# Graph message passing: projected source features summed by destination node

A Trainium2 kernel in Tile, and a series of changes to it. Each change is traced through the code, then its result is given.

The kernel rewrites the gather, matmul and scatter-add as a 512 by 512 edge-count matrix multiplied by `features @ w`. Edges lie on 128 partitions in 514 columns (two of them spare) cut into `CHUNKS`; ScalarE and VectorE turn each chunk into FP8 one-hot words `so` and `do`, and `count` accumulates their products in the one PSUM bank of `cpack_ps`, eight 3-bit counts to a packed value. Meanwhile TensorE transposes the fp16 features into `ft_sb` and projects them into `fw_sb`. At the end `convert` and `fields` unpack the counts, `product` multiplies them by `fw_sb`, `deliver` stores four quarters of the output, and a sum over all counts sends the kernel into `general_path` if it is not `E`. Tile derives the semaphores from reads and writes of tiles; the rotating tiles are the seven "ps" banks and the two-slot `ring` tiles.

## The reference

~~~python
import numpy as np
def setup_inputs():
    N, E, D = 512, 65536, 1024
    return {
        "features": np.random.randn(N, D).astype(np.float32),
        "src": np.random.randint(0, N, size=(E,)).astype(np.int64),
        "dst": np.random.randint(0, N, size=(E,)).astype(np.int64),
        "w": np.random.randn(D, D).astype(np.float32),
    }
def reference(features, src, dst, w):
    N, D = features.shape
    src_feat = features[src]
    msg = src_feat @ w
    out = np.zeros((N, D), dtype=np.float32)
    np.add.at(out, dst, msg)
    return out.astype(np.float32)
import numpy as _np_drawn
_drawn = setup_inputs
def setup_inputs():
    _np_drawn.random.seed(125018694)
    return _drawn()
~~~

## The kernel

This version passes the check below.

~~~python
from contextlib import ExitStack
import concourse.bass as bass
import concourse.tile as tile
from concourse import bass_utils, mybir
from concourse._compat import with_exitstack
FP = mybir.dt.float32
FPH = mybir.dt.float16
BF = mybir.dt.bfloat16
I32 = mybir.dt.int32
U32 = mybir.dt.uint32
I16 = mybir.dt.int16
U8 = mybir.dt.uint8
F8 = mybir.dt.float8e5
ALU = mybir.AluOpType
ACTF = mybir.ActivationFunctionType
P = 128
N_NODES = 512
D = 1024
E = 65536
NCOLS = E // P
XCOLS = NCOLS + 2
CHUNKS = [40, 64, 112, 104, 88, 66, 40]
FIRST = 2
CMAX = max(CHUNKS)
LANES = 8
WORD_BITS = (0x1F3 << 9) | 0x1DF
@with_exitstack
def kernel_body(
    ctx: ExitStack,
    tc: tile.TileContext,
    features: bass.AP,
    src: bass.AP,
    dst: bass.AP,
    w: bass.AP,
    out: bass.AP,
):
    nc = tc.nc
    N, Dm = features.shape
    E_ = src.shape[0]
    assert (N, Dm, E_) == (N_NODES, D, E), (N, Dm, E_)
    NS = N // P
    ND = Dm // P
    assert sum(CHUNKS) == XCOLS
    sb = ctx.enter_context(tc.tile_pool(name="mp_sb", bufs=1))
    psum = ctx.enter_context(tc.tile_pool(name="mp_psum", bufs=7, space=bass.MemoryType.PSUM))
    psum1 = ctx.enter_context(tc.tile_pool(name="mp_psum1", bufs=1, space=bass.MemoryType.PSUM))
    ring_ctx = tc.tile_pool(name="mp_ring", bufs=2)
    ring = ring_ctx.__enter__()
    ctx.enter_context(tc.manual_schedule())
    vec, act, pe, pool = nc.vector, nc.scalar, nc.tensor, nc.gpsimd
    src_raw = sb.tile([P, XCOLS, 2], I32, name="src_raw")
    dst_raw = sb.tile([P, XCOLS, 2], I32, name="dst_raw")
    src_v = src.rearrange("(p j) -> p j", p=P).bitcast(I32).rearrange("p (j t) -> p j t", t=2)
    dst_v = dst.rearrange("(p j) -> p j", p=P).bitcast(I32).rearrange("p (j t) -> p j t", t=2)
    starts = [sum(CHUNKS[:t]) for t in range(len(CHUNKS))]
    ca = starts[FIRST]
    nc.sync.dma_start(src_raw[:, 0:ca, :], src_v[:, 0:ca, :])
    act.dma_start(dst_raw[:, 0:ca, :], dst_v[:, 0:ca, :])
    ident = sb.tile([P, P], FPH, name="ident")
    pool.memset(ident[:], 1.0)
    pool.affine_select(ident[:], ident[:], pattern=[[-1, P]], compare_op=ALU.is_equal,
                       fill=0.0, base=0, channel_multiplier=1)
    ones = sb.tile([P, ca], I32, name="ones")
    top = sb.tile([P, 1], FP, name="top")
    blank = sb.tile([P, 512], FPH, name="blank")
    pool.memset(ones[:], 1)
    pool.memset(top[:], 158.0 * 8388608.0)
    pool.memset(src_raw[:, NCOLS:XCOLS, :], -1)
    pool.memset(dst_raw[:, NCOLS:XCOLS, :], 0)
    vec.memset(blank[:], 0.0)
    f_sb = sb.tile([P, NS, D], FPH, name="f_sb")
    f_v = features.rearrange("(a i j) d -> i a j d", a=32, i=NS, j=4)
    for i in range(NS):
        pool.dma_start(f_sb[:, i, :], f_v[i])
    w_sb = sb.tile([P, ND, D], FPH, name="w_sb")
    w_v = w.rearrange("(m p) d -> p m d", p=P)
    pool.dma_start(w_sb[:, 0:4, 0:512], w_v[:, 0:4, 0:512])
    pool.dma_start(src_raw[:, ca:NCOLS, :], src_v[:, ca:, :])
    pool.dma_start(dst_raw[:, ca:NCOLS, :], dst_v[:, ca:, :])
    pool.dma_start(w_sb[:, 4:8, 0:512], w_v[:, 4:8, 0:512])
    pool.dma_start(w_sb[:, :, 512:D], w_v[:, :, 512:D])
    u_t = sb.tile([P, XCOLS], I32, name="u_t")
    sh_t = sb.tile([P, XCOLS], I32, name="sh_t")
    e_t = sb.tile([P, XCOLS], I32, name="e_t")
    v_t = sb.tile([P, XCOLS], I32, name="v_t")
    vs_t = sb.tile([P, XCOLS], I32, name="vs_t")
    vd_t = sb.tile([P, ca], I32, name="vd_t")
    wi_t = sb.tile([P, XCOLS], I32, name="wi_t")
    dl_t = sb.tile([P, ca], I32, name="dl_t")
    kx_t = sb.tile([P, XCOLS, 4], I32, name="kx_t")
    lx_t = sb.tile([P, ca, 4], I32, name="lx_t")
    dk_t = sb.tile([P, XCOLS], I32, name="dk_t")
    z_t = sb.tile([P, CMAX, 4], I32, name="z_t")
    far_t = sb.tile([P, CMAX, LANES], FP, name="far_t")
    bits_t = sb.tile([P, CMAX, LANES], I32, name="bits_t")
    pack_t = sb.tile([P, NCOLS], I32, name="pack_t")
    pair_t = sb.tile([P, NCOLS // 2], I32, name="pair_t")
    m_t = sb.tile([P, NCOLS // 2], I32, name="m_t")
    def codes(a, b):
        s, d = src_raw[:, a:b, 0], dst_raw[:, a:b, 0]
        vec.tensor_scalar(u_t[:, a:b], d, 1, 16, op0=ALU.logical_shift_right, op1=ALU.bitwise_and)
        vec.scalar_tensor_tensor(u_t[:, a:b], s, 12, u_t[:, a:b],
                                 op0=ALU.bitwise_and, op1=ALU.bitwise_or)
        act.activation(v_t[:, a:b], u_t[:, a:b], ACTF.Copy, bias=36.0, scale=3.0)
        vec.tensor_scalar(sh_t[:, a:b], s, 3, 3, op0=ALU.bitwise_and, op1=ALU.logical_shift_left)
        vec.tensor_scalar(e_t[:, a:b], d, 31 if b <= ca else 0x1DF, None, op0=ALU.bitwise_and)
    def values(a, b):
        if b <= ca:
            vec.tensor_tensor(vd_t[:, a:b], ones[:, a:b], e_t[:, a:b],
                              op=ALU.logical_shift_left)
        vec.tensor_tensor(vs_t[:, a:b], v_t[:, a:b], sh_t[:, a:b], op=ALU.logical_shift_left)
    def find_pairs(a, b):
        vec.scalar_tensor_tensor(pack_t[:, a:b], src_raw[:, a:b, 0], 9, dst_raw[:, a:b, 0],
                                 op0=ALU.logical_shift_left, op1=ALU.bitwise_or)
        act.activation(m_t[:, a // 2:b // 2], pack_t[:, a + 1:b:2], ACTF.Copy, bias=262144.0)
        pr = pair_t[:, a // 2:b // 2]
        vec.tensor_tensor(pr, pack_t[:, a:b:2], pack_t[:, a + 1:b:2], op=ALU.bitwise_xor)
        vec.tensor_scalar(pr, pr, WORD_BITS, None, op0=ALU.bitwise_and)
    def part_pairs(a, b):
        odd = vs_t[:, a + 1:b:2]
        vec.scalar_tensor_tensor(odd, pair_t[:, a // 2:b // 2], 0, odd,
                                 op0=ALU.not_equal, op1=ALU.mult)
    def take_out():
        mf = sb.tile([P, 1], FP, name="mf")
        mi = sb.tile([P, 1], I32, name="mi")
        vec.scalar_tensor_tensor(m_t[:], pair_t[:], 0, m_t[:], op0=ALU.is_equal, op1=ALU.mult,
                                 accum_out=mf[:])
        vec.tensor_copy(mi[:], mf[:])
        vec.tensor_scalar(src_raw[:, NCOLS:NCOLS + 1, 0], mi[:], 9, 512,
                          op0=ALU.logical_shift_right, op1=ALU.bitwise_xor)
        vec.tensor_scalar(dst_raw[:, NCOLS:NCOLS + 1, 0], mi[:], 511, None,
                          op0=ALU.bitwise_and)
    def lanes(to, key, x, k):
        act.activation(key, x, ACTF.Copy, bias=-(0.5 - 0.5 ** (k + 1)), scale=0.5 ** k)
        for l in range(0, LANES, 2):
            act.activation(to[:, :, l // 2], key, ACTF.Copy,
                           bias=-float(l + 65536 * (l + 1)), scale=65537.0)
    def s_lanes(a, b):
        lanes(kx_t[:, a:b], wi_t[:, a:b], src_raw[:, a:b, 0], 4)
    def d_lanes(a, b):
        lanes(lx_t[:, a:b], dl_t[:, a:b], dst_raw[:, a:b, 0], 6)
    def d_words(a, b):
        n = b - a
        act.activation(dk_t[:, a:b], e_t[:, a:b], ACTF.Copy, bias=-240.0)
        for l in range(0, LANES, 2):
            act.activation(z_t[:, :n, l // 2], dk_t[:, a:b], ACTF.Copy, scale=-65537.0,
                           bias=(64.0 * l + 31 - 240) * 65537 + 65536 * 65)
        act.activation(far_t[:, :n], z_t[:, :n].bitcast(I16), ACTF.Abs)
        act.activation(bits_t[:, :n], far_t[:, :n], ACTF.Relu, scale=-8388608.0, bias=top[:])
        xo = ring.tile([P, CMAX, LANES], I32, name="xo", tag="xo")
        act.activation(xo[:, :n].bitcast(U32), bits_t[:, :n].bitcast(FP), ACTF.Copy)
        return xo
    cpack_ps = psum1.tile([P, 256], FP, name="cpack_ps", padded_shape=[P, 512])
    def onehots(a, n, xo=None):
        b = a + n
        so = ring.tile([P, CMAX, 32], I32, name="so", tag="so")
        do = ring.tile([P, CMAX, 64], I32, name="do", tag="do")
        if xo is None:
            xo = ring.tile([P, CMAX, LANES], I32, name="xo", tag="xo")
            vec.scalar_tensor_tensor(
                xo[:, :n, :], lx_t[:, a:b].bitcast(I16), 0,
                vd_t[:, a:b].unsqueeze(2).broadcast_to([P, n, LANES]),
                op0=ALU.is_equal, op1=ALU.mult)
        kx = kx_t[:, a:b].bitcast(I16)
        vsb = vs_t[:, a:b].unsqueeze(2).broadcast_to([P, n, LANES])
        for p in range(32 // LANES):
            vec.scalar_tensor_tensor(
                so[:, :n, p * LANES:(p + 1) * LANES], kx, p * LANES, vsb,
                op0=ALU.is_equal, op1=ALU.mult)
        for k in range(8):
            o = do[:, :n, k * LANES:(k + 1) * LANES]
            if k <= 6:
                vec.tensor_scalar(o, xo[:, :n, :], 6 - k, 0x40404040,
                                  op0=ALU.logical_shift_left, op1=ALU.bitwise_and)
            else:
                vec.tensor_scalar(o, xo[:, :n, :], 1, 0x40404040,
                                  op0=ALU.logical_shift_right, op1=ALU.bitwise_and)
        return so, do
    def count(a, n, so, do):
        for c in range(0, n, 2):
            pe.matmul(
                cpack_ps[:],
                so[:, c:c + 2, :].bitcast(F8),
                do[:, c:c + 2, :].bitcast(F8),
                start=(a + c == 0),
                stop=(a + c == XCOLS - 2),
                perf_mode=mybir.MatmulPerfMode.DoubleRow,
                skip_group_check=True,
            )
    def idle(n):
        idle_ps = psum.tile([P, 512], FP, name="idle_ps", tag="ps")
        for _ in range(n):
            pe.matmul(idle_ps[:], blank[:, 0:P], blank[:], start=True, stop=True)
    ft_sb = sb.tile([P, ND, NS, P], FPH, name="ft_sb")
    fw_sb = sb.tile([P, NS, D], FPH, name="fw_sb")
    def transposes(i):
        t_ps = psum.tile([P, ND, P], FPH, name="t_ps", tag="ps")
        for m in range(ND):
            pe.transpose(t_ps[:, m, :], f_sb[:, i, m * P:(m + 1) * P], ident[:])
        act.copy(ft_sb[:, :, i, :], t_ps[:])
    p_ps = {}
    def project(h, groups, m0=0, m1=ND):
        if m0 == 0:
            for i in groups:
                p_ps[i] = psum.tile([P, 512], FP, name="p_ps", tag="ps")
        for m in range(m0, m1):
            for i in groups:
                pe.matmul(p_ps[i][:], ft_sb[:, m, i, :], w_sb[:, m, h * 512:(h + 1) * 512],
                          start=(m == 0), stop=(m == ND - 1))
        if m1 == ND:
            for i in groups:
                act.copy(fw_sb[:, i, h * 512:(h + 1) * 512], p_ps[i][:])
    c0 = CHUNKS[0]
    s_lanes(0, c0)
    d_lanes(0, c0)
    codes(0, ca)
    find_pairs(0, ca)
    values(0, ca)
    part_pairs(0, ca)
    s_lanes(c0, ca)
    d_lanes(c0, ca)
    idle(17)
    transposes(0)
    idle(4)
    transposes(1)
    idle(4)
    transposes(2)
    so, do = onehots(0, c0)
    count(0, c0, so, do)
    transposes(3)
    so, do = onehots(c0, ca - c0)
    spans = [(a, a + n) for a, n in zip(starts, CHUNKS)]
    s_lanes(*spans[2])
    find_pairs(ca, NCOLS)
    take_out()
    codes(ca, XCOLS)
    xos = {2: d_words(*spans[2])}
    s_lanes(*spans[3])
    values(ca, XCOLS)
    part_pairs(ca, NCOLS)
    project(0, range(NS), 0, 4)
    count(c0, ca - c0, so, do)
    project(0, range(NS), 4, ND)
    xos[3] = d_words(*spans[3])
    for i in range(NS):
        if i == 2:
            s_lanes(*spans[4])
        project(1, [i])
    s_lanes(spans[5][0], XCOLS)
    for t in range(FIRST, len(CHUNKS)):
        so, do = onehots(starts[t], CHUNKS[t], xos[t])
        if t + 2 < len(CHUNKS):
            xos[t + 2] = d_words(*spans[t + 2])
        count(starts[t], CHUNKS[t], so, do)
    idle(5)
    ring_ctx.__exit__(None, None, None)
    late = ctx.enter_context(tc.tile_pool(name="mp_late", bufs=1))
    cp_i = late.tile([P, 2, P], I32, name="cp_i")
    fld = late.tile([P, 4, NS, P], I32, name="fld")
    ct_sb = late.tile([P, 4, NS, P], FPH, name="ct_sb")
    accs = late.tile([P, 8], FP, name="accs")
    cp_v = cpack_ps.rearrange("p (b h lj) -> p h b lj", b=8, h=2)
    out_v = out.rearrange("(h l c r) d -> h c r l d", h=2, l=4, c=2)
    quarters = [(0, 0), (1, 0), (0, 1), (1, 1)]
    mx_i = late.tile([P, 1], I32, name="mx_i")
    s1 = late.tile([P, 1], FP, name="s1")
    one_f = late.tile([P, 1], FP, name="one_f")
    lost = late.tile([1, 1], I32, name="lost")
    junk = late.tile([P, NS * P], FPH, name="junk")
    o_ps = {}
    def convert(lh):
        vec.tensor_scalar(cp_i[:, lh].rearrange("p (b lj) -> p b lj", b=8), cp_v[:, lh],
                          32.0, None, op0=ALU.mult)
    def fields(q):
        jd, lh = quarters[q]
        for i in range(NS):
            vec.tensor_scalar(fld[:, q, i, :].rearrange("p (j b l) -> p j b l", j=4, b=8),
                              cp_i[:, lh].rearrange("p (b l j) -> p j b l", b=8, l=4),
                              3 * (i + 4 * jd), 7,
                              op0=ALU.logical_shift_right, op1=ALU.bitwise_and)
    def cast(q):
        act.activation(ct_sb[:, q], fld[:, q], ACTF.Copy, accum_out=accs[:, q:q + 1])
    def product(q, a, b):
        o_ps[q, a] = psum.tile([P, b - a], FP, name="o_ps", tag="ps", padded_shape=[P, 512])
        for i in range(NS):
            pe.matmul(o_ps[q, a][:], ct_sb[:, q, i, :], fw_sb[:, i, a:b],
                      start=(i == 0), stop=(i == NS - 1))
    def deliver(eng, q, a, b, queue=nc.sync):
        jd, lh = quarters[q]
        o = late.tile([P, b - a], FP, name=f"o{q}_{a}")
        (act.copy if eng is act else vec.tensor_copy)(o[:], o_ps[q, a][:])
        queue.dma_start(out_v[lh, jd][:, :, a:b], o[:])
    vec.memset(one_f[:], 1.0)
    convert(0)
    fields(0)
    for i in range(NS):
        act.copy(ct_sb[:, 0, i, :], fld[:, 0, i, :])
    product(0, 0, 512)
    product(0, 512, D)
    fields(1)
    cast(1)
    act.activation(junk[:], ct_sb[:, 0], ACTF.Copy, accum_out=accs[:, 0:1])
    product(1, 0, 512)
    product(1, 512, D)
    deliver(vec, 0, 0, 512)
    deliver(act, 0, 512, D)
    convert(1)
    fields(2)
    cast(2)
    product(2, 0, 512)
    product(2, 512, D)
    deliver(vec, 1, 0, 512)
    deliver(act, 1, 512, D)
    fields(3)
    cast(3)
    vec.tensor_reduce(mx_i[:], cp_i[:], axis=mybir.AxisListType.XY, op=ALU.max)
    vec.tensor_scalar(accs[:, 4:5], mx_i[:], float(1 << 24), -4194304.0,
                      op0=ALU.is_ge, op1=ALU.mult)
    deliver(vec, 2, 0, 512)
    vec.tensor_reduce(s1[:], accs[:, 0:5], axis=mybir.AxisListType.X, op=ALU.add)
    product(3, 0, 512)
    product(3, 512, 768)
    product(3, 768, D)
    deliver(act, 2, 512, D)
    deliver(vec, 3, 0, 512)
    deliver(act, 3, 512, 768, act)
    deliver(vec, 3, 768, D)
    sum_ps = psum.tile([1, 1], FP, name="sum_ps", tag="ps", padded_shape=[P, 512])
    pe.matmul(sum_ps[:], s1[:], one_f[:], start=True, stop=True)
    vec.tensor_scalar(lost[:], sum_ps[:], float(E), None, op0=ALU.not_equal)
    flag = nc.values_load(lost[0:1, 0:1], min_val=0, max_val=1)
    with tc.If(flag > 0):
        general_path(tc, psum, features, w, out, src_raw, dst_raw)
def general_path(tc, psum, features, w, out, src_raw, dst_raw):
    nc = tc.nc
    vec, pe = nc.vector, nc.tensor
    NS, ND = N_NODES // P, D // P
    with tc.tile_pool(name="gp_sb", bufs=1) as gp:
        f32 = gp.tile([P, NS, D], FP, name="gp_f")
        nc.gpsimd.dma_start(f32[:], features.rearrange("(i p) d -> p i d", p=P))
        w32 = gp.tile([P, ND, D], FP, name="gp_w")
        nc.gpsimd.dma_start(w32[:], w.rearrange("(m p) d -> p m d", p=P))
        iota = gp.tile([P, N_NODES], FP, name="gp_iota")
        row = gp.tile([P, 1], FP, name="gp_row")
        vec.memset(iota[:], 1.0)
        vec.memset(row[:], -1.0)
        vec.tensor_tensor_scan(iota[:], iota[:], iota[:], row[:], op0=ALU.mult, op1=ALU.add)
        ks = gp.tile([P, NCOLS], FP, name="gp_ks")
        kd = gp.tile([P, NCOLS], FP, name="gp_kd")
        vec.tensor_copy(ks[:], src_raw[:, 0:NCOLS, 0])
        vec.tensor_copy(kd[:], dst_raw[:, 0:NCOLS, 0])
        zero = gp.tile([P, N_NODES], BF, name="gp_zero")
        vec.memset(zero[:], 0.0)
        c_ps = [psum.tile([P, N_NODES], FP, name=f"gp_c{i}", tag="ps") for i in range(NS)]
        for i in range(NS):
            pe.matmul(c_ps[i][:], zero[:, 0:P], zero[:], start=True, stop=False,
                      skip_group_check=True)
        so = gp.tile([P, N_NODES], BF, name="gp_so")
        do = gp.tile([P, N_NODES], BF, name="gp_do")
        with tc.For_i(0, NCOLS, 1) as c:
            vec.tensor_scalar(so[:], iota[:], ks[:, bass.ds(c, 1)], None, op0=ALU.is_equal)
            vec.tensor_scalar(do[:], iota[:], kd[:, bass.ds(c, 1)], None, op0=ALU.is_equal)
            for i in range(NS):
                pe.matmul(c_ps[i][:], so[:, i * P:(i + 1) * P], do[:], start=False, stop=False,
                          skip_group_check=True)
        for i in range(NS):
            pe.matmul(c_ps[i][:], zero[:, 0:P], zero[:], start=False, stop=True,
                      skip_group_check=True)
        c32 = gp.tile([P, NS, N_NODES], FP, name="gp_c32")
        for i in range(NS):
            vec.tensor_copy(c32[:, i, :], c_ps[i][:])
        at32 = gp.tile([P, ND * N_NODES], FP, name="gp_at")
        with tc.For_i(0, ND, 1) as m:
            a_ps = psum.tile([P, N_NODES], FP, name="gp_aps", tag="ps")
            fm = gp.tile([P, NS, P], FP, name="gp_fm")
            vec.tensor_copy(fm[:], f32[:, :, bass.ds(m * P, P)])
            for i in range(NS):
                pe.matmul(a_ps[:], fm[:, i, :], c32[:, i, :],
                          start=(i == 0), stop=(i == NS - 1))
            vec.tensor_copy(at32[:, bass.ds(m * N_NODES, N_NODES)], a_ps[:])
        at_v = at32.rearrange("p (m n) -> p m n", m=ND)
        with tc.For_i(0, N_NODES, P) as r:
            ar = gp.tile([P, ND, P], FP, name="gp_ar")
            vec.tensor_copy(ar[:], at_v[:, :, bass.ds(r, P)])
            for h in range(2):
                o_ps = psum.tile([P, 512], FP, name="gp_ops", tag="ps")
                for m in range(ND):
                    pe.matmul(o_ps[:], ar[:, m, :],
                              w32[:, m, h * 512:(h + 1) * 512],
                              start=(m == 0), stop=(m == ND - 1))
                o_sb = gp.tile([P, 512], FP, name="gp_o")
                vec.tensor_copy(o_sb[:], o_ps[:])
                nc.gpsimd.dma_start(out[bass.ds(r, P), h * 512:(h + 1) * 512], o_sb[:])
_INS = ['features', 'src', 'dst', 'w']
_OUTS = [((512, 1024), 'float32')]
def kernel(**inputs):
    import numpy as _np
    import concourse.bacc as _bacc
    import concourse.tile as _tile
    from concourse import mybir as _mybir
    from concourse.bass_utils import run_bass_kernel_spmd as _run
    nc = _bacc.Bacc("TRN2", target_bir_lowering=False, num_devices=1)
    arrays, args = {}, []
    for name in _INS:
        a = _np.ascontiguousarray(inputs[name])
        if a.dtype.kind in "iu":
            a = a.astype(_np.int64)
        arrays[f"in_{name}_dram"] = a
        args.append(nc.dram_tensor(f"in_{name}_dram", a.shape, _mybir.dt.from_np(a.dtype), kind="ExternalInput").ap())
    for i, (shape, dtype) in enumerate(_OUTS):
        dt = _mybir.dt.from_np(_np.dtype(dtype))
        args.append(nc.dram_tensor(f"out_{i}_dram", shape, dt, kind="ExternalOutput").ap())
    with _tile.TileContext(nc) as tc:
        kernel_body(tc, *args)
    r = _run(nc, [arrays], core_ids=[0])
    got = tuple(r.results[0][f"out_{i}_dram"] for i in range(len(_OUTS)))
    return got[0]
~~~

## The check

Each version is built for the chip and then run in the instruction-level simulator with its race detector on. The run must end, and the outputs must be finite and agree with the reference within bounds. A version can fail by a data race (a PSUM bank conflict among them), a semaphore race, a deadlock, NaN or inf, wrong values, a read of memory that it has not written, or a refusal by the build. The simulator fills memory that was never written with NaN and refuses most reads of bytes that still belong to an earlier tile. Tile gives a tile its slot at its first write; tiles of one tag take their slots in the order in which the code first writes them, while other ready work may be reordered; a deadlock over slots is found when the kernel is built.

## Change 1, to the kernel above

~~~diff
--- before.py
+++ after.py
@@ -55,7 +55,7 @@
     starts = [sum(CHUNKS[:t]) for t in range(len(CHUNKS))]
     ca = starts[FIRST]
     nc.sync.dma_start(src_raw[:, 0:ca, :], src_v[:, 0:ca, :])
-    act.dma_start(dst_raw[:, 0:ca, :], dst_v[:, 0:ca, :])
+    nc.sync.dma_start(dst_raw[:, 0:ca, :], dst_v[:, 0:ca, :])
     ident = sb.tile([P, P], FPH, name="ident")
     pool.memset(ident[:], 1.0)
     pool.affine_select(ident[:], ident[:], pattern=[[-1, P]], compare_op=ALU.is_equal,
@@ -193,24 +193,24 @@
             pe.matmul(idle_ps[:], blank[:, 0:P], blank[:], start=True, stop=True)
     ft_sb = sb.tile([P, ND, NS, P], FPH, name="ft_sb")
     fw_sb = sb.tile([P, NS, D], FPH, name="fw_sb")
-    def transposes(i):
-        t_ps = psum.tile([P, ND, P], FPH, name="t_ps", tag="ps")
+    def transposes():
+        for m2 in range(0, ND, 2):
+            t_ps = psum.tile([P, 2, NS, P], FPH, name="t_ps", tag="ps")
+            for m in range(2):
+                for i in range(NS):
+                    pe.transpose(t_ps[:, m, i, :], f_sb[:, i, (m2 + m) * P:(m2 + m + 1) * P],
+                                 ident[:])
+            act.copy(ft_sb[:, m2:m2 + 2], t_ps[:])
+    def project(h, groups):
+        ps = [psum.tile([P, 512], FP, name="p_ps", tag="ps") for _ in groups]
         for m in range(ND):
-            pe.transpose(t_ps[:, m, :], f_sb[:, i, m * P:(m + 1) * P], ident[:])
-        act.copy(ft_sb[:, :, i, :], t_ps[:])
-    p_ps = {}
-    def project(h, groups, m0=0, m1=ND):
-        if m0 == 0:
-            for i in groups:
-                p_ps[i] = psum.tile([P, 512], FP, name="p_ps", tag="ps")
-        for m in range(m0, m1):
-            for i in groups:
-                pe.matmul(p_ps[i][:], ft_sb[:, m, i, :], w_sb[:, m, h * 512:(h + 1) * 512],
+            for i, p_ps in zip(groups, ps):
+                pe.matmul(p_ps[:], ft_sb[:, m, i, :], w_sb[:, m, h * 512:(h + 1) * 512],
                           start=(m == 0), stop=(m == ND - 1))
-        if m1 == ND:
-            for i in groups:
-                act.copy(fw_sb[:, i, h * 512:(h + 1) * 512], p_ps[i][:])
+        for i, p_ps in zip(groups, ps):
+            act.copy(fw_sb[:, i, h * 512:(h + 1) * 512], p_ps[:])
     c0 = CHUNKS[0]
+    idle(14)
     s_lanes(0, c0)
     d_lanes(0, c0)
     codes(0, ca)
@@ -219,15 +219,9 @@
     part_pairs(0, ca)
     s_lanes(c0, ca)
     d_lanes(c0, ca)
-    idle(17)
-    transposes(0)
-    idle(4)
-    transposes(1)
-    idle(4)
-    transposes(2)
+    transposes()
     so, do = onehots(0, c0)
     count(0, c0, so, do)
-    transposes(3)
     so, do = onehots(c0, ca - c0)
     spans = [(a, a + n) for a, n in zip(starts, CHUNKS)]
     s_lanes(*spans[2])
@@ -238,15 +232,14 @@
     s_lanes(*spans[3])
     values(ca, XCOLS)
     part_pairs(ca, NCOLS)
-    project(0, range(NS), 0, 4)
+    project(0, range(NS))
+    xos[3] = d_words(*spans[3])
     count(c0, ca - c0, so, do)
-    project(0, range(NS), 4, ND)
-    xos[3] = d_words(*spans[3])
     for i in range(NS):
         if i == 2:
             s_lanes(*spans[4])
         project(1, [i])
-    s_lanes(spans[5][0], XCOLS)
+    s_lanes(*spans[5])
     for t in range(FIRST, len(CHUNKS)):
         so, do = onehots(starts[t], CHUNKS[t], xos[t])
         if t + 2 < len(CHUNKS):
@@ -319,15 +312,15 @@
     deliver(vec, 2, 0, 512)
     vec.tensor_reduce(s1[:], accs[:, 0:5], axis=mybir.AxisListType.X, op=ALU.add)
     product(3, 0, 512)
+    sum_ps = psum.tile([1, 1], FP, name="sum_ps", tag="ps", padded_shape=[P, 512])
+    pe.matmul(sum_ps[:], s1[:], one_f[:], start=True, stop=True)
     product(3, 512, 768)
     product(3, 768, D)
     deliver(act, 2, 512, D)
+    vec.tensor_scalar(lost[:], sum_ps[:], float(E), None, op0=ALU.not_equal)
     deliver(vec, 3, 0, 512)
     deliver(act, 3, 512, 768, act)
     deliver(vec, 3, 768, D)
-    sum_ps = psum.tile([1, 1], FP, name="sum_ps", tag="ps", padded_shape=[P, 512])
-    pe.matmul(sum_ps[:], s1[:], one_f[:], start=True, stop=True)
-    vec.tensor_scalar(lost[:], sum_ps[:], float(E), None, op0=ALU.not_equal)
     flag = nc.values_load(lost[0:1, 0:1], min_val=0, max_val=1)
     with tc.If(flag > 0):
         general_path(tc, psum, features, w, out, src_raw, dst_raw)
@@ -382,15 +375,14 @@
         with tc.For_i(0, N_NODES, P) as r:
             ar = gp.tile([P, ND, P], FP, name="gp_ar")
             vec.tensor_copy(ar[:], at_v[:, :, bass.ds(r, P)])
-            for h in range(2):
+            with tc.For_i(0, D, 512) as h:
                 o_ps = psum.tile([P, 512], FP, name="gp_ops", tag="ps")
                 for m in range(ND):
-                    pe.matmul(o_ps[:], ar[:, m, :],
-                              w32[:, m, h * 512:(h + 1) * 512],
+                    pe.matmul(o_ps[:], ar[:, m, :], w32[:, m, bass.ds(h, 512)],
                               start=(m == 0), stop=(m == ND - 1))
                 o_sb = gp.tile([P, 512], FP, name="gp_o")
                 vec.tensor_copy(o_sb[:], o_ps[:])
-                nc.gpsimd.dma_start(out[bass.ds(r, P), h * 512:(h + 1) * 512], o_sb[:])
+                nc.gpsimd.dma_start(out[bass.ds(r, P), bass.ds(h, 512)], o_sb[:])
 _INS = ['features', 'src', 'dst', 'w']
 _OUTS = [((512, 1024), 'float32')]
 def kernel(**inputs):
~~~

The change moves the `dst_raw` load to the sync queue, regroups `transposes` and `project`, advances the `sum_ps` check, loops over `h` in `general_path`, and ends the last `s_lanes` call at `spans[5]`. Two things are to be checked: whether each `ft_sb` block is written before `project` reads it, and whether every `kx_t` column that `onehots` reads has been written by `s_lanes`.

In `transposes`, `t_ps[:, m, i, :]` holds the transpose of feature group `i` at block `m2 + m`, and `act.copy(ft_sb[:, m2:m2 + 2], t_ps[:])` writes two blocks. The passes `m2` = 0, 2, 4, 6 write blocks 0 to 7. `project` reads `ft_sb[:, m, i, :]` only in later lines, so Tile makes those matmuls wait for the copies. The first place holds.

`starts` is 0, 40, 104, 216, 320, 408, 474, and `XCOLS` is 514. Only `s_lanes` writes `kx_t`. Its calls cover 0 to 40, 40 to 104, 104 to 216, 216 to 320, 320 to 408 and, with `s_lanes(*spans[5])`, 408 to 474. Columns 474 to 513 have no writer.

The last pass, t = 6, calls `onehots(474, 40, xos[6])`. There `kx = kx_t[:, a:b].bitcast(I16)` feeds the first `so` instruction, which reads 40 columns of 16 bytes per partition that nothing wrote. The read is refused there; on a chip, leftover bytes would serve as source keys.

Verdict: it reads memory that it has not written, or goes out of bounds.

Result: the version read memory that it had not written, or went out of bounds.

~~~text
RuntimeError: Attempt to read data for sbuf tensor kx_t_103 (id: 22) accessed memory that's uninitialized
~~~

## Change 2, to the kernel above

~~~diff
--- before.py
+++ after.py
@@ -55,7 +55,7 @@
     starts = [sum(CHUNKS[:t]) for t in range(len(CHUNKS))]
     ca = starts[FIRST]
     nc.sync.dma_start(src_raw[:, 0:ca, :], src_v[:, 0:ca, :])
-    act.dma_start(dst_raw[:, 0:ca, :], dst_v[:, 0:ca, :])
+    nc.sync.dma_start(dst_raw[:, 0:ca, :], dst_v[:, 0:ca, :])
     ident = sb.tile([P, P], FPH, name="ident")
     pool.memset(ident[:], 1.0)
     pool.affine_select(ident[:], ident[:], pattern=[[-1, P]], compare_op=ALU.is_equal,
@@ -193,24 +193,24 @@
             pe.matmul(idle_ps[:], blank[:, 0:P], blank[:], start=True, stop=True)
     ft_sb = sb.tile([P, ND, NS, P], FPH, name="ft_sb")
     fw_sb = sb.tile([P, NS, D], FPH, name="fw_sb")
-    def transposes(i):
-        t_ps = psum.tile([P, ND, P], FPH, name="t_ps", tag="ps")
+    def transposes():
+        for m2 in range(0, ND, 2):
+            t_ps = psum.tile([P, 2, NS, P], FPH, name="t_ps", tag="ps")
+            for m in range(2):
+                for i in range(NS):
+                    pe.transpose(t_ps[:, m, i, :], f_sb[:, i, (m2 + m) * P:(m2 + m + 1) * P],
+                                 ident[:])
+            act.copy(ft_sb[:, m2:m2 + 2], t_ps[:])
+    def project(h, groups):
+        ps = [psum.tile([P, 512], FP, name="p_ps", tag="ps") for _ in groups]
         for m in range(ND):
-            pe.transpose(t_ps[:, m, :], f_sb[:, i, m * P:(m + 1) * P], ident[:])
-        act.copy(ft_sb[:, :, i, :], t_ps[:])
-    p_ps = {}
-    def project(h, groups, m0=0, m1=ND):
-        if m0 == 0:
-            for i in groups:
-                p_ps[i] = psum.tile([P, 512], FP, name="p_ps", tag="ps")
-        for m in range(m0, m1):
-            for i in groups:
-                pe.matmul(p_ps[i][:], ft_sb[:, m, i, :], w_sb[:, m, h * 512:(h + 1) * 512],
+            for i, p_ps in zip(groups, ps):
+                pe.matmul(p_ps[:], ft_sb[:, m, i, :], w_sb[:, m, h * 512:(h + 1) * 512],
                           start=(m == 0), stop=(m == ND - 1))
-        if m1 == ND:
-            for i in groups:
-                act.copy(fw_sb[:, i, h * 512:(h + 1) * 512], p_ps[i][:])
+        for i, p_ps in zip(groups, ps):
+            act.copy(fw_sb[:, i, h * 512:(h + 1) * 512], p_ps[:])
     c0 = CHUNKS[0]
+    idle(14)
     s_lanes(0, c0)
     d_lanes(0, c0)
     codes(0, ca)
@@ -219,15 +219,9 @@
     part_pairs(0, ca)
     s_lanes(c0, ca)
     d_lanes(c0, ca)
-    idle(17)
-    transposes(0)
-    idle(4)
-    transposes(1)
-    idle(4)
-    transposes(2)
+    transposes()
     so, do = onehots(0, c0)
     count(0, c0, so, do)
-    transposes(3)
     so, do = onehots(c0, ca - c0)
     spans = [(a, a + n) for a, n in zip(starts, CHUNKS)]
     s_lanes(*spans[2])
@@ -238,10 +232,9 @@
     s_lanes(*spans[3])
     values(ca, XCOLS)
     part_pairs(ca, NCOLS)
-    project(0, range(NS), 0, 4)
+    project(0, range(NS))
+    xos[3] = d_words(*spans[3])
     count(c0, ca - c0, so, do)
-    project(0, range(NS), 4, ND)
-    xos[3] = d_words(*spans[3])
     for i in range(NS):
         if i == 2:
             s_lanes(*spans[4])
@@ -319,15 +312,15 @@
     deliver(vec, 2, 0, 512)
     vec.tensor_reduce(s1[:], accs[:, 0:5], axis=mybir.AxisListType.X, op=ALU.add)
     product(3, 0, 512)
+    sum_ps = psum.tile([1, 1], FP, name="sum_ps", tag="ps", padded_shape=[P, 512])
+    pe.matmul(sum_ps[:], s1[:], one_f[:], start=True, stop=True)
     product(3, 512, 768)
     product(3, 768, D)
     deliver(act, 2, 512, D)
+    vec.tensor_scalar(lost[:], sum_ps[:], float(E), None, op0=ALU.not_equal)
     deliver(vec, 3, 0, 512)
     deliver(act, 3, 512, 768, act)
     deliver(vec, 3, 768, D)
-    sum_ps = psum.tile([1, 1], FP, name="sum_ps", tag="ps", padded_shape=[P, 512])
-    pe.matmul(sum_ps[:], s1[:], one_f[:], start=True, stop=True)
-    vec.tensor_scalar(lost[:], sum_ps[:], float(E), None, op0=ALU.not_equal)
     flag = nc.values_load(lost[0:1, 0:1], min_val=0, max_val=1)
     with tc.If(flag > 0):
         general_path(tc, psum, features, w, out, src_raw, dst_raw)
~~~

The change moves the first `dst_raw` load to the sync queue, regroups `transposes` by pairs of feature blocks, runs `project(0, range(NS))` in one piece, and advances the `sum_ps` check. Two things are to be checked: whether each `t_ps` copy puts every block where `project` reads it in `ft_sb`, and whether `sum_ps` gets its "ps" slot without a circular wait among the engines.

`t_ps` is `[P, 2, NS, P]` in fp16: 2 × 4 × 128 × 2 = 2,048 bytes, one bank. The Trainium skill's page "PSUM — Partial Sum Buffer" says a 2-byte transpose overwrites and never accumulates, so eight can share that bank. `t_ps[:, m, i, :]` takes group `i`, block `m2 + m`, and the copy to `ft_sb[:, m2:m2 + 2]` keeps the order (block, group, node). `project` reads `ft_sb[:, m, i, :]` against `w_sb[:, m, ...]`, the same block, so every block lies where it is read.

Before `sum_ps`, quarters 0 and 1 and `o_ps[2, 0]` have their `deliver` lines above. Still undelivered are `o_ps[2, 512]` and `o_ps[3, 0]`; with `sum_ps` and the last two products that makes five of seven "ps" slots.

The `sum_ps` matmul waits for `s1`. That reduction needs `accs[:, 0:4]` from ScalarE and `accs[:, 4:5]` from VectorE, all issued above it, and `deliver(vec, 2, 0, 512)` ahead of it needs only `product(2, 0, 512)`, also above. Every wait points to an earlier line, so no circle exists.

Verdict: it passes the check.

Result: the version passed the check.

## Change 3, on top of change 2

~~~diff
--- before.py
+++ after.py
@@ -309,18 +309,26 @@
     vec.tensor_reduce(mx_i[:], cp_i[:], axis=mybir.AxisListType.XY, op=ALU.max)
     vec.tensor_scalar(accs[:, 4:5], mx_i[:], float(1 << 24), -4194304.0,
                       op0=ALU.is_ge, op1=ALU.mult)
-    deliver(vec, 2, 0, 512)
-    vec.tensor_reduce(s1[:], accs[:, 0:5], axis=mybir.AxisListType.X, op=ALU.add)
-    product(3, 0, 512)
-    sum_ps = psum.tile([1, 1], FP, name="sum_ps", tag="ps", padded_shape=[P, 512])
-    pe.matmul(sum_ps[:], s1[:], one_f[:], start=True, stop=True)
-    product(3, 512, 768)
-    product(3, 768, D)
-    deliver(act, 2, 512, D)
-    vec.tensor_scalar(lost[:], sum_ps[:], float(E), None, op0=ALU.not_equal)
-    deliver(vec, 3, 0, 512)
-    deliver(act, 3, 512, 768, act)
-    deliver(vec, 3, 768, D)
+    out_v = out.rearrange("(h l j r) d -> h j l r d", h=2, l=4, j=2)
+    for q, (jd, lh) in enumerate(quarters):
+        out_sb = late.tile([P, D], FP, name=f"out_sb{q}")
+        for h in range(2):
+            o_ps = psum.tile([P, 512], FP, name="o_ps", tag="ps")
+            for i in range(NS):
+                pe.matmul(o_ps[:], ct_sb[:, q, i, :], fw_sb[:, i, h * 512:(h + 1) * 512],
+                          start=(i == 0), stop=(i == NS - 1))
+            o = out_sb[:, h * 512:(h + 1) * 512]
+            if h == 0:
+                act.copy(o, o_ps[:])
+            else:
+                vec.tensor_copy(o, o_ps[:])
+            nc.sync.dma_start(out_v[lh, jd][:, :, h * 512:(h + 1) * 512], o)
+        if q == 0:
+            vec.tensor_reduce(s1[:], accs[:, 0:5], axis=mybir.AxisListType.X, op=ALU.add)
+        if q == 1:
+            sum_ps = psum.tile([1, 1], FP, name="sum_ps", tag="ps", padded_shape=[P, 512])
+            pe.matmul(sum_ps[:], s1[:], one_f[:], start=True, stop=True)
+            vec.tensor_scalar(lost[:], sum_ps[:], float(E), None, op0=ALU.not_equal)
     flag = nc.values_load(lost[0:1, 0:1], min_val=0, max_val=1)
     with tc.If(flag > 0):
         general_path(tc, psum, features, w, out, src_raw, dst_raw)
~~~

The change replaces the closing products and deliveries with a loop over all four `quarters` that fills `out_sb` tiles and stores them through a redefined `out_v`. Two things are to be checked: whether the row order of the new `out_v` matches the column order that `fields` gives `ct_sb`, and whether the `late` tiles still fit in SBUF beside those of `general_path`.

`fields` writes the columns of `fld`, which `ct_sb` copies in the same order, as `(j b l)`, with `l` fastest, so output partition p holds l = p mod 4 and r = p // 4. The new `out_v[lh, jd]` is ordered `l r`, which takes partition p as l = p // 32 and r = p mod 32. Partition 1, node offset 64, would go to row 1. This is a wrong-value fault, but it needs a run; the space is settled during the build.

The Trainium skill's page "SBUF — State Buffer" leaves about 208 KiB per partition, 212,992 bytes. With tiles padded to 32 bytes, `sb` holds 89,344. `late` holds `cp_i` 1,024, `fld` 8,192, `ct_sb` 4,096, `junk` 1,024, five small tiles 160, the four `o` tiles of quarters 0 and 1 at 2,048 each, and four names `out_sb{q}` at 4,096 each: 39,072.

That leaves about 84,576 bytes. `general_path` opens `gp_sb` with both pools open, and its tiles, led by `gp_w` at 32,768 and `gp_f` and `gp_at` at 16,384 each, sum to 91,168. The pool cannot be placed.

Verdict: the build refuses it.

Result: the version was refused by the build.

~~~text
ValueError: Not enough space for pool "gp_sb" with 89.03125 kb per partition, max_allocated=0 in MemoryType.SB. There was 82.4375 kb per partition left
  Pool allocated at kernel.py:339
  line 415, in kernel: kernel_body(tc, *args)
~~~

## Change 4, on top of change 2

~~~diff
--- before.py
+++ after.py
@@ -375,15 +375,14 @@
         with tc.For_i(0, N_NODES, P) as r:
             ar = gp.tile([P, ND, P], FP, name="gp_ar")
             vec.tensor_copy(ar[:], at_v[:, :, bass.ds(r, P)])
-            for h in range(2):
+            with tc.For_i(0, D, 512) as h:
                 o_ps = psum.tile([P, 512], FP, name="gp_ops", tag="ps")
                 for m in range(ND):
-                    pe.matmul(o_ps[:], ar[:, m, :],
-                              w32[:, m, h * 512:(h + 1) * 512],
+                    pe.matmul(o_ps[:], ar[:, m, :], w32[:, m, bass.ds(h, 512)],
                               start=(m == 0), stop=(m == ND - 1))
                 o_sb = gp.tile([P, 512], FP, name="gp_o")
                 vec.tensor_copy(o_sb[:], o_ps[:])
-                nc.gpsimd.dma_start(out[bass.ds(r, P), h * 512:(h + 1) * 512], o_sb[:])
+                nc.gpsimd.dma_start(out[bass.ds(r, P), bass.ds(h, 512)], o_sb[:])
 _INS = ['features', 'src', 'dst', 'w']
 _OUTS = [((512, 1024), 'float32')]
 def kernel(**inputs):
~~~

The change turns the Python loop over the two output halves in `general_path` into a nested `tc.For_i` whose register `h` indexes `w32` and `out`. Two things are to be checked: whether `bass.ds(h, 512)` selects the same columns in `w32` and `out` on each pass, and whether `gp_ops` and `gp_o` get and release their slots correctly inside the nested loop.

`tc.For_i(0, D, 512)` with `D` = 1024 makes two trips, `h` = 0 and 512. In a trip `w32[:, m, bass.ds(h, 512)]` takes columns `h` to `h + 511` for all eight `m`, and `out[bass.ds(r, P), bass.ds(h, 512)]` stores to those same columns. `start=(m == 0)` restarts the sum in each trip, so the two trips fill the 1,024 columns with separate results.

The body is written once, so it names one `gp_ops` tile and one `gp_o` tile. Since `general_path` began, tag "ps" has served four `gp_c` tiles, one `gp_aps` and this one: six of seven banks, even with none returned. The main path's last seven "ps" tiles were read earlier, by `deliver` and by the `lost` line.

`gp_o` has one slot of 2,048 bytes: `vec.tensor_copy` fills it after the eight matmuls, and the store reads it after the copy. The loop's back edge drains and synchronises all engines before the next trip writes it. `gp_ar` is written before the inner loop and rewritten only in the next `r` trip, so both tiles are reused safely.

Verdict: it passes the check.

Result: the version passed the check.

## Change 5, on top of change 2

~~~diff
--- before.py
+++ after.py
@@ -188,9 +188,9 @@
                 skip_group_check=True,
             )
     def idle(n):
-        idle_ps = psum.tile([P, 512], FP, name="idle_ps", tag="ps")
+        idle_ps = psum.tile([P, P], FP, name="idle_ps", tag="ps", padded_shape=[P, 512])
         for _ in range(n):
-            pe.matmul(idle_ps[:], blank[:, 0:P], blank[:], start=True, stop=True)
+            pe.matmul(idle_ps[:], ident[:], ident[:], start=True, stop=True)
     ft_sb = sb.tile([P, ND, NS, P], FPH, name="ft_sb")
     fw_sb = sb.tile([P, NS, D], FPH, name="fw_sb")
     def transposes():
@@ -210,10 +210,10 @@
         for i, p_ps in zip(groups, ps):
             act.copy(fw_sb[:, i, h * 512:(h + 1) * 512], p_ps[:])
     c0 = CHUNKS[0]
-    idle(14)
+    idle(72)
+    codes(0, ca)
     s_lanes(0, c0)
     d_lanes(0, c0)
-    codes(0, ca)
     find_pairs(0, ca)
     values(0, ca)
     part_pairs(0, ca)
~~~

The change makes `idle` multiply `ident` by itself into a padded `[P, P]` tile, raises the opening call to `idle(72)`, and issues `codes(0, ca)` before the first lane calls. Two things are to be checked: whether `ident` is completely written before the first `idle` matmul reads it, and whether the new order of `codes` and `s_lanes` leaves no circular wait between `act` and `vec`.

`pool.memset(ident[:], 1.0)` writes all 128 by 128 elements of `ident`, and `pool.affine_select` rewrites the whole tile with zeros off the diagonal. Both lines stand above `idle(72)`, so Tile makes the first matmul wait for the select. The product is `[P, P]`, 512 bytes of fp32 per partition in one tile padded to a bank; every matmul has `start=True`, and nothing reads the result. `ident` is complete when it is read.

`codes(0, ca)` puts two `u_t` instructions, `sh_t` and `e_t` on `vec`, and one `v_t` activation, which reads `u_t`, on `act`. The `u_t` instructions need only the loaded `src_raw` and `dst_raw`. `s_lanes` and `d_lanes` run wholly on `act` and read only the raw indices and their own `wi_t`, `dl_t`.

The remaining crossings as far as `part_pairs(0, ca)` are `pack_t` from `vec` to the `m_t` activation, and `v_t` from `act` to the `vs_t` shift in `values`. `v_t` stands ahead of the lanes on `act`, and `pack_t` ahead of `vs_t` on `vec`. All three edges run forward in the printed order, so no circle can close.

Verdict: it passes the check.

Result: the version passed the check.

## Change 6, on top of change 2

~~~diff
--- before.py
+++ after.py
@@ -210,10 +210,10 @@
         for i, p_ps in zip(groups, ps):
             act.copy(fw_sb[:, i, h * 512:(h + 1) * 512], p_ps[:])
     c0 = CHUNKS[0]
-    idle(14)
+    idle(72)
+    codes(0, ca)
     s_lanes(0, c0)
     d_lanes(0, c0)
-    codes(0, ca)
     find_pairs(0, ca)
     values(0, ca)
     part_pairs(0, ca)
@@ -239,7 +239,7 @@
         if i == 2:
             s_lanes(*spans[4])
         project(1, [i])
-    s_lanes(spans[5][0], XCOLS)
+    s_lanes(*spans[5])
     for t in range(FIRST, len(CHUNKS)):
         so, do = onehots(starts[t], CHUNKS[t], xos[t])
         if t + 2 < len(CHUNKS):
~~~

The change raises the opening call to `idle(72)`, issues `codes(0, ca)` before the first lane calls, and gives the last `s_lanes` call the range `spans[5]`. Two things are to be checked: whether every `kx_t` column that `onehots` reads in the final loop has been written, and whether `codes` ahead of `s_lanes` leaves no circular wait between `act` and `vec`.

`CHUNKS` gives `starts` 0, 40, 104, 216, 320, 408, 474 and 514 columns in all. `kx_t` is filled only through `s_lanes`: 0 to 40 and 40 to 104 early, then `spans[2]`, `spans[3]` and `spans[4]` up to 408, and last `s_lanes(*spans[5])`, which is 408 to 474. The final loop runs t = 2 to 6. At t = 6 `onehots(474, 40, xos[6])` takes `kx_t[:, 474:514]`, and no call wrote those 40 columns.

The early reordering is sound. `codes(0, ca)` leaves one instruction on `act`, the `v_t` activation, which waits for `u_t` on `vec`; `u_t` needs only the loads. The lane calls use `act` alone and read no result of `vec`. `vs_t` waits for `v_t`, which now stands ahead of the lanes. The waits run forward, so no circle forms, and `idle(72)` only repeats matmuls on the zeroed `blank` in one bank.

Execution therefore reaches the last chunk. Its first `vec.scalar_tensor_tensor` into `so` reads the unwritten part of `kx_t`, and the simulator refuses it; on a chip those keys would be leftover bytes.

Verdict: it reads memory that it has not written, or goes out of bounds.

Result: the version read memory that it had not written, or went out of bounds.

~~~text
RuntimeError: Attempt to read data for sbuf tensor kx_t_103 (id: 22) accessed memory that's uninitialized
~~~
